# A change to a kernel

A Trainium2 kernel in raw Bass. Each change is traced through the code before it is run; then its result is given, and at the end why.

## The inputs

From the reference program:

~~~python
D_MODEL = 1024
BATCH = 1
SEQ = 512
DEPTH = 1
NSA_HEADS = 8
NSA_KV_GROUPS = 2
NSA_GROUP = NSA_HEADS // NSA_KV_GROUPS
NSA_HEAD_DIM = 64
ROPE_DIM = NSA_HEAD_DIM // 4
ROPE_THETA = 500000.0
CMP_BLOCK = 32
CMP_STRIDE = 16
CMP_HIDDEN = 256
SLC_BLOCK = 64
SLC_TOPK = 16
WINDOW = 512
Q_BLOCK = 128
RET_HEADS = 4
RET_QK_DIM = 128
RET_V_DIM = 256
RET_CHUNK = 128
RET_ROPE_THETA = 10000.0
D_FF = 2816
CONV_WIDTH = 3
EPS = 1e-6
NEG = -1e30
NSA_Q_W = NSA_HEADS * NSA_HEAD_DIM
NSA_KV_W = NSA_KV_GROUPS * NSA_HEAD_DIM
RET_QK_W = RET_HEADS * RET_QK_DIM
RET_V_W = RET_HEADS * RET_V_DIM
IN_SPLITS = (NSA_Q_W, 6 * NSA_KV_W, 3 * NSA_HEADS, RET_QK_W, RET_QK_W, RET_V_W, RET_V_W, 2 * D_MODEL)
IN_PROJ_W = sum(IN_SPLITS)
DEPTH_2 = 2
CHUNK = 64
PLE_DIM = 256
MIX_WIDTH = D_MODEL // 2
POOL_WINDOWS = (2, 4, 8, 16)
POOL_GROUPS = len(POOL_WINDOWS)
POOL_GROUP_DIM = MIX_WIDTH // POOL_GROUPS
ATTN_HEADS = 4
ATTN_HEAD_DIM = MIX_WIDTH // (2 * ATTN_HEADS)
N_BRANCHES = 3
def setup_inputs(seed=0):
    out = dict(first_inputs(seed))
    for name, value in second_inputs(seed + 1).items():
        if name != "x":
            out[name + "_2"] = value
    return out
def setup_inputs(seed=0):
    import zlib
    import numpy as np
    out = dict(_drawn_inputs(seed))
    spreads = {}
    factors = {'cmp_pe_k': 200.0,
     'cmp_pe_v': 8.0,
     'ret_gn_w': 6.121,
     'norm_ffn_w': 2.694,
     'ffn_conv_b': 4.808,
     'lam_k1_2': 5.075,
     'norm_ple_g_2': 3.775}
    for name, (base, spread) in spreads.items():
        noise = np.random.default_rng([zlib.crc32(name.encode()), seed]).standard_normal(out[name].shape)
        drawn = base * np.exp(spread * noise) if base else spread * noise
        out[name] = jnp.asarray(drawn.astype(out[name].dtype))
    for name, factor in factors.items():
        out[name] = (out[name] * factor).astype(out[name].dtype)
    return out
~~~

## The kernel

This version passes the check below. Parts that the changes do not touch are left out, as marked.

~~~python
from contextlib import ExitStack, contextmanager
import numpy as np
import concourse.bass as bass
from concourse import mybir
F32 = mybir.dt.float32
F32R = mybir.dt.float32r
ALU = mybir.AluOpType
ACT = mybir.ActivationFunctionType
AX = mybir.AxisListType
P = 128
S = 512
QT = S // P
# ... lines 13 to 19 left out
HEADS, KVG, DH = 8, 2, 64
CMP_BLOCK, CMP_STRIDE, CMP_HIDDEN = 32, 16, 256
NCMP = (S - CMP_BLOCK) // CMP_STRIDE + 1
ROPE_DIM, ROPE_THETA = DH // 4, 500000.0
RH, RDK, RDV, RET_THETA = 4, 128, 256, 10000.0
# ... lines 25 to 32 left out
CMP_UNITS = 8
RET_UNITS = 8
# ... lines 35 to 38 left out
U_CMP = NSA_UNITS
U_RET = U_CMP + CMP_UNITS
# ... lines 41 to 52 left out
C1_MIX, C1_FFN, C1_FIN, C1_GN = 0, 8, 16, 24
# ... lines 54 to 62 left out
PAR_N = max(C1_N, C2_N)
# ... lines 64 to 69 left out
N_RET, N_LAYER = 85, 308
POOLED = [1, 0, 1, 0]
SWAP_RET = [(i + 16) % 32 for i in range(32)]
class Count:
    def __init__(self, start=0):
        self.base, self.k = start, 0
    def now(self):
        return self.base + self.k
    def due(self, n=1):
        self.k += n
        return self.now()
    def up(self, n=1):
        self.k += n
        return n
@contextmanager
def repeat(eng, n, rises):
    start = [(t.base, t.k) for t, _ in rises]
    with eng.Fori(0, n) as i:
        for (t, rise), (base, k) in zip(rises, start):
            t.base, t.k = base + i * rise + k, 0
        yield i
        for m, (t, rise) in enumerate(rises):
            assert t.k == rise, (f"count {m} of the loop", t.k, rise)
    for (t, rise), (base, k) in zip(rises, start):
        t.base, t.k = base, k + n * rise
def build(nc, stream, xT, tab, decay, rope, par1, par2, pT, out):
    ctx = ExitStack()
    with ctx:
        def sb(name, shape, dt=F32):
            return ctx.enter_context(nc.sbuf_tensor(name, shape, dt))
        def sem(name):
            return ctx.enter_context(nc.semaphore(name))
        bank = [ctx.enter_context(nc.psum_tensor(f"bank{i}", [P, S], F32)) for i in range(2)]
        both = ctx.enter_context(nc.psum_tensor("both", [P, 2 * S], F32))
        bank += [both[:, 0:S], both[:, S:2 * S]]
        bank += [ctx.enter_context(nc.psum_tensor(f"bank{i}", [P, S], F32)) for i in range(4, 8)]
        scores = both[:, :].rearrange("p (e s) -> p e s", e=2)
        b_s0, b_s1, b_cmp, b_o, b_r0, b_r1 = bank[2:8]
# ... lines 108 to 112 left out
        y_hi = sb("y_hi", [P, 12, S], F32R)
        y_lo = sb("y_lo", [P, 12, S], F32R)
        h = sb("h", [P, KD, S])
        m = sb("m", [P, KD, S])
        par = sb("par", [P, PAR_N])
        cst = sb("cst", [P, K_N])
        rstd = sb("rstd", [P, S])
        ssum = sb("ssum", [P, S])
# ... lines 121 to 123 left out
        tile_c = sb("tile_c", [P, S])[:, :]
        prob = sb("prob", [P, 2, S])
        pt = sb("pt", [P, 2, S])
        small = sb("small", [P, 64])
        mix_gain = sb("mix_gain", [P, LAYERS * KD])
        work = sb("work", [P, 9 * S + 288])
# ... lines 130 to 132 left out
        tile_a, tile_b, tile_d = ta[:, 16:], tb[:, 16:], td[:, 16:]
        eps = small[:, 60:61]
        decay_t = h[:, 0:4, :]
        rope_cn, rope_sn, rope_cr, rope_sr = (h[:, 4 + i, :] for i in range(4))
        def w1(at, n):
            return work[:, at:at + n]
        k_sw = [w1(g * S, S) for g in range(KVG)]
# ... lines 140 to 146 stand in the diff
        gn = w1(at + 160, QT * 24).rearrange("p (i c) -> p i c", c=24)
        gates = small[:, 28:52].rearrange("p (i c) -> p i c", c=6)
        final_gain, start_gain, start_root = (small[:, 28 + 8 * i:36 + 8 * i] for i in range(3))
        eps_squared = small[:, 61:62]
        hid = w1(at + 256, 128).rearrange("p (k c) -> p k c", c=64)
        hidden_rows = (tile_c, tile_b)
        pc = w1(at + 384, 32)
        ptc = w1(at + 416, P)
        rq, rk = h[:, 4, :], h[:, 5, :]
        qt, q_turned = tile_d, m[:, 7, :]
        xc_hi = [y_hi[:, 2 * i:2 * i + 2, :].rearrange("p a s -> p (a s)")[:, 0:992]
# ... lines 158 to 187 left out
        y_tile_ready = sem("y_tile_ready")
# ... lines 189 to 193 left out
        to_transpose = sem("to_transpose")
        transposed = sem("transposed")
        gelu_ready = sem("gelu_ready")
        root_inverted = sem("root_inverted")
# ... lines 198 to 203 stand in the diff
        max_ready = sem("max_ready")
        exp_ready = sem("exp_ready")
        probs_ready = sem("probs_ready")
        probs_transposed = sem("probs_transposed")
        probs_copied = sem("probs_copied")
        values_added = sem("values_added")
        attention_out_read = sem("attention_out_read")
        attention_out_rounded = sem("attention_out_rounded")
        retention_input_ready = sem("retention_input_ready")
        product_ready = sem("product_ready")
        product_read = sem("product_read")
        vector_step = sem("vector_step")
# ... lines 216 to 222 left out
        def _(sp):
            sp.dma_start(par[:, 0:C1_FFN], par1[:, 0:C1_FFN]).then_inc(first_gain_landed, 16)
# ... lines 225 to 242 left out
        def _(pool):
            def lo_part(u, j):
                s, cols = conv_unit_slot(j)
                pool.wait_ge(hi_done, u + 1)
                for q in range(LO_PARTS):
                    part = slice(cols.start + q * UNIT // LO_PARTS, cols.start + (q + 1) * UNIT // LO_PARTS)
                    pool.tensor_tensor(w_lo[:, s, part], raw[:, s, part], w_hi[:, s, part],
                                       ALU.subtract).then_inc(lo_done, 1)
            with pool.Fori(0, U_RET // 4) as g:
                for j in range(4):
# ... lines 253 to 278 stand in the diff
                    lo_part(g * 4 + j, j)
            for j in range(3):
                lo_part(GROUPS * 4 + j, j)
        @block.scalar
        def _(act):
            def hi_part(u0, j):
                g4 = u0 + (j // 4) * 4
                j %= 4
                s, cols = conv_unit_slot(j)
# ... lines 288 to 290 left out
                act.activation(w_hi[:, s, cols], raw[:, s, cols], ACT.Copy).then_inc(hi_done, 1)
            def ahead(u0, j):
                hi_part(u0, j + 3)
            pre, res = Count(), Count()
            tables = Count(1)
            sump, root = Count(), Count()
            mx, ex = Count(), Count()
            gelu = Count()
            ptp, ptr, pv = Count(), Count(), Count()
            def load_table(func):
                act.wait_ge(table_loaded, tables.now())
                act.activation(small[:, 54:55], small[:, 55:56], func)\
                    .then_inc(table_loaded, tables.up())
            def tile_root(dst, src, scale, load=True, floor=eps):
                if load:
                    load_table(ACT.Sqrt)
                act.wait_ge(square_sum_done, sump.due())
                act.activation(dst, src, ACT.Sqrt, bias=floor, scale=scale)\
                    .then_inc(root_ready, root.up())
            def square(k, scale=1.0):
                act.activation(m[:, k, :], h[:, k, :], ACT.Square, scale=scale).then_inc(x_square_ready, 1)
            def operand_hi(k, gain):
                act.activation(a_hi[:, k, :], h[:, k, :], ACT.Copy, scale=gain).then_inc(hi_tile_ready, 1)
# ... lines 314 to 316 left out
            act.activation(w_hi[:, 0, 0:UNIT], raw[:, 0, 0:UNIT], ACT.Copy).then_inc(hi_done, 1)
# ... lines 318 to 322 left out
            act.dma_start(par[:, C1_FFN:C1_N], par1[:, C1_FFN:C1_N]).then_inc(parameters_landed, 16)
# ... lines 324 to 340 left out
            act.activation(gn, gn, ACT.Sigmoid).then_inc(activated, res.up())
            for j in range(CMP_UNITS):
                if j in (4, 7):
                    load_table(ACT.Gelu_apprx_tanh)
                    kv = j // 6
                    act.wait_ge(evac, U_CMP + kv * 4 + 8)
                    act.activation(hidden_rows[kv][0:KVG * NCMP, 0:CMP_HIDDEN],
                                   hidden_rows[kv][0:KVG * NCMP, 0:CMP_HIDDEN], ACT.Gelu_apprx_tanh)\
# ... lines 349 to 354 stand in the diff
                    ins = act.activation(dst, src, ACT.Exp, bias=small[:, b:b + 1], scale=last_scale,
                                         accum_out=small[:, b + 4:b + 5])
                ins.then_inc(exp_ready, ex.up())
            def copy_transposed(parts):
                act.wait_ge(values_added, pv.due())
                act.wait_ge(probs_transposed, ptp.due())
# ... lines 361 to 368 stand in the diff
                    n = (i + 1) * P
# ... lines 370 to 384 stand in the diff
            for half in range(2):
# ... lines 386 to 391 stand in the diff
                    act.wait_ge(evac, U_YB + j + 5)
                    act.activation(tile_a, tile_a, ACT.Sigmoid).then_inc(activated, res.up())
            run(U_MIX, MIX_UNITS)
            tile_root(rstd[:, :], b_r1[:, :], 1.0 / D)
            act.wait_ge(to_activate, pre.due())
            act.activation(start_root, start_root, ACT.Sqrt, bias=eps).then_inc(activated, res.up())
            act.wait_ge(activated, res.now())
# ... lines 399 to 403 left out
            for c in FFN_CHUNKS:
                with repeat(act, c // 2, [(pre, 2), (res, 2)]) as b:
                    for j in range(4):
                        ahead(b * 4 + u, j)
                        if j % 2 == 1:
                            act.wait_ge(to_activate, pre.due())
                            act.activation(tile_c, tile_c, ACT.Silu).then_inc(activated, res.up())
# ... lines 411 to 424 left out
            for layer in range(LAYERS):
                ul = layer * L_UNITS + U_L
                act.wait_ge(parameters_used, layer + 1)
                act.dma_start(par[:, 0:C2_N], par2[layer]).then_inc(parameters_landed, 16)
# ... lines 429 to 433 left out
                act.activation(lam, lam, ACT.Exp).then_inc(activated, res.up())
# ... lines 435 to 498 left out
        def _(pe):
            pe.sem_inc(unit_done, 4)
            pe.sem_inc(values_added, 1)
            a_rdy, y_rdy = Count(), Count()
            sums, sump = Count(), Count()
            tin, tout = Count(), Count()
            cx, cp = Count(), Count()
            score, prb, ptp, ptr, pv = (Count() for _ in range(5))
            ofree = Count()
            rin, rps, rfree = Count(), Count(), Count()
            def product(dst, w, rhs_hi, rhs_lo, nk, first=None, start=True, stop=True, ks=None, read=None):
                s, c0 = w
                for k in (range(nk) if ks is None else ks):
                    if first is not None:
                        first(k)
                    cols = slice(c0 + k * P, c0 + (k + 1) * P)
# ... lines 515 to 521 left out
            def unit(u0, j, lag, dsts, rhs, nk, first=None, start=True, stop=True, read=None):
                s, cols = conv_unit_slot(j)
                pe.wait_ge(lo_done, u0 * LO_PARTS + (j + 1) * LO_PARTS)
                pe.wait_ge(evac, u0 + (j + 5 - lag))
                hi, lo = rhs
# ... lines 527 to 543 left out
            def transposes(dst, src, n=QT):
                pe.wait_ge(to_transpose, tin.due())
# ... lines 546 to 564 left out
            for j in range(NSA_UNITS):
                unit(0, j, 4, [bank4(j)], a_op(), 8 if j < 11 else 1, x_tile if j == 0 else None)
                if j == 0:
                    pe.wait_ge(x_square_ready, KD)
                    pe.matmul(b_r1[:, :], ones, m[:, KD - 1, :], start=False, stop=True,
                              skip_group_check=True).then_inc(square_sum_done, sump.up())
# ... lines 571 to 576 left out
            def hidden_unit(kv, q):
                j = kv * 4 + q
                s, cols = conv_unit_slot(j)
# ... lines 580 to 597 left out
            def compress(kv):
                pe.wait_ge(hidden_ready, kv + 1)
                w2 = par[:, C1_W2 + kv * 128:C1_W2 + (kv + 1) * 128].rearrange("p (k d) -> p k d", d=DH)
                for g in range(KVG):
                    for k in range(2):
# ... lines 603 to 606 left out
                        else:
                            ins = pe.matmul(b_r1[0:NCMP, g * DH:(g + 1) * DH], hc, w2[:, k, :],
                                            start=k == 0, stop=k == 1)
                ins.then_inc(compressed, cp.up())
            pe.wait_ge(y_tile_ready, y_rdy.due())
            for q in range(4):
                hidden_unit(0, q)
            pe.wait_ge(y_tile_ready, y_rdy.due())
            for q in range(4):
                hidden_unit(1, q)
                if q == 1:
                    hidden_transposes(0)
# ... lines 619 to 629 stand in the diff
                def ret_transposes(dst, src):
                    pe.wait_ge(retention_input_ready, rin.due())
                    for a in range(QT):
                        ins = pe.transpose(dst[:, a * P:(a + 1) * P], src[:, a * P:(a + 1) * P], ident)
                    ins.then_inc(product_ready, rps.up())
                def ret_values(e, dst):
                    at = 0
                    for a in range(QT):
                        n = S - a * P
                        ins = pe.matmul(dst[:, a * P:S], rv[:, a, e * P:(e + 1) * P], rp[:, at:at + n],
                                        start=a == 0, stop=a == QT - 1, skip_group_check=True)
                        at += n
                    ins.then_inc(product_ready, rps.up())
                def attention_scores(j):
# ... lines 644 to 646 left out
                    cols = slice(i * P, (i + 1) * P)
                    pe.matmul(b_cmp[:, 0:NCMP], qt[rows, cols], kc[rows, 0:NCMP], start=True, stop=True)
                    for half, dst in enumerate((b_s0, b_s1)):
                        at = slice(half * DH, (half + 1) * DH)
                        ins = pe.matmul(dst[:, 0:n], (q_turned if half != g else qt)[at, cols],
                                        k_sw[g][at, 0:n], start=True, stop=True)
                    ins.then_inc(scores_ready, score.up())
                def attention_transposes(j):
                    pe.wait_ge(probs_ready, prb.due())
# ... lines 656 to 658 left out
                    pe.transpose(b_cmp[0:NCMP, 0:P], pc[:, 0:NCMP], ident)\
                        .then_inc(probs_transposed, ptp.up())
                def attention_values(j):
                    g, i = j // QT, j % QT
                    if i == 0:
                        pe.wait_ge(attention_out_read, ofree.due())
# ... lines 665 to 667 left out
                    for a in range(i + 1):
                        for half in range(2):
                            rows = slice(half * DH, (half + 1) * DH)
                            ins = pe.matmul(b_o[rows, col], v_sw[g][:, a, rows], pt[:, half, a * P:(a + 1) * P],
                                            start=half == 1 and a == 0, stop=a == i, skip_group_check=True)
                    ins.then_inc(values_added, pv.up())
                def retention_products(j):
                    if j == 2:
                        pe.wait_ge(retention_input_ready, rin.due())
                        ret_scores(0, b_r0)
                        ret_scores(1, b_r1)
                    if j == 3:
                        pe.wait_ge(product_read, rfree.due())
                        ret_transposes(b_r0, tile_c)
# ... lines 682 to 697 stand in the diff
                def beside(j, k):
                    if k == 3 and j > 2:
                        retention_products(j - 1)
                    if k == (5 if j % QT > 1 else 6):
                        attention_transposes(j)
                attention_scores(0)
                for j in range(RET_UNITS):
# ... lines 705 to 707 left out
                    pe.wait_ge(probs_copied, ptr.due())
                    if j < RET_UNITS - 1:
# ... lines 710 to 715 left out
            def together(u0, ways, late, rhs, nk, first, lags=()):
                hi, lo = rhs
                for part in (range(nk - late), range(nk - late, nk)):
                    for j in range(ways):
                        s, cols = conv_unit_slot(j)
# ... lines 721 to 735 left out
            pe.wait_ge(attention_out_rounded, KVG * RH)
            pairs(U_YA, YA_UNITS, y_op(8), 4)
            for j in range(YB_UNITS):
                if j == 1:
                    pe.wait_ge(y_tile_ready, y_rdy.due(RH * 2))
# ... lines 741 to 753 left out
            for layer in range(LAYERS):
# ... lines 755 to 761 left out
                def attention_scores(s):
                    hd, i = s // QT, s % QT
                    n = (i + 1) * P
                    if i == 0:
                        pe.wait_ge(retention_input_ready, rin.due())
# ... lines 767 to 770 left out
                    ins.then_inc(scores_ready, score.up())
# ... lines 772 to 815 left out
                for slot in range(16):
                    unit(ul + L_MIX, slot, 2, [bank[slot % 2][:, :]], a_op(), 8,
                         lambda k, slot=slot: mixed(slot, k))
# ... lines 819 to 850 left out
        def _(dve):
# ... lines 852 to 855 left out
            a_rdy, y_rdy = Count(), Count()
            pre, res, root = Count(), Count(), Count()
            sums = Count()
            tin, tout = Count(), Count()
            cp = Count()
            score, mx, ex, prb, pv = (Count() for _ in range(5))
            pv.k = 1
            ofree, rounded = Count(1), Count()
            rin, rps, rfree = Count(), Count(), Count()
# ... lines 865 to 938 left out
            for kv in range(2):
                scaled(tile_a, bank4(kv), 0, kv)
                t16 = tile_a.rearrange("p (c r) -> p c r", r=CMP_STRIDE)
                for g in range(KVG):
                    for par_ in range(2):
                        for half in range(2):
                            src = t16[g * DH:(g + 1) * DH, half:half + NCMP, par_::2]
# ... lines 946 to 956 left out
                V.tensor_tensor(xc_lo[kv], xc, xc_hi[kv], ALU.subtract)\
                    .then_inc(y_tile_ready, y_rdy.up())
                V.wait_ge(y_tile_ready, y_rdy.now())
# ... lines 960 to 980 left out
            def hidden_in(kv):
                arrive(U_CMP, kv * 4 + 3)
                V.tensor_copy(hidden_rows[kv][0:KVG * NCMP, 0:CMP_HIDDEN],
                              bank[kv][0:KVG * NCMP, 0:CMP_HIDDEN]).then_inc(evac, 4)
# ... lines 985 to 995 left out
            V.tensor_copy(kc[:, 0:NCMP], b_r0[:, 0:NCMP]).then_inc(vector_step, steps.up())
            hidden_out(1)
            V.wait_ge(compressed, cp.due())
            V.tensor_copy(vc[0:NCMP, :], b_r1[0:NCMP, 0:P]).then_inc(vector_step, steps.up())
            V.wait_ge(activated, res.due())
            def maxima(i, mask, scale, cmp=0):
                n = (i + 1) * P
                V.wait_ge(scores_ready, score.due())
# ... lines 1004 to 1011 left out
                V.tensor_reduce(small[:, 8 + cmp:10 + cmp], scores[:, :, 0:n], AX.X, ALU.max)\
                    .then_inc(vector_step, steps.up())
                if cmp:
                    V.tensor_reduce(small[:, 8:9], b_cmp[:, 0:NCMP], AX.X, ALU.max)\
                        .then_inc(vector_step, steps.up())
                V.wait_ge(vector_step, steps.now())
                b = 2 + cmp
                V.tensor_scalar(small[:, 0:b], small[:, 8:8 + b], -scale, None, ALU.mult)\
                    .then_inc(max_ready, mx.up())
# ... lines 1021 to 1038 stand in the diff
                maxima(j % QT, causal, DH ** -0.5, cmp=1)
            def step_probs(t, j):
                g, i = j // QT, j % QT
                n = (i + 1) * P
                V.wait_ge(exp_ready, ex.due())
                V.reciprocal(small[:, 12:15], small[:, 4:7]).then_inc(vector_step, steps.up())
                V.wait_ge(vector_step, steps.now())
                gate = [gates[:, i, 3 * g + b:3 * g + b + 1] for b in range(3)]
                V.scalar_tensor_tensor(out=pc[:, 0:NCMP], in0=pc[:, 0:NCMP], scalar=small[:, 12:13],
                                       in1=cst[:, K_CMPM + i * NCMP:K_CMPM + (i + 1) * NCMP],
                                       op0=ALU.mult, op1=ALU.mult).then_inc(vector_step, steps.up())
                V.tensor_scalar(prob[:, 0, 0:n], prob[:, 0, 0:n], small[:, 13:14], gate[1],
# ... lines 1051 to 1054 left out
                V.tensor_scalar(prob[:, 1, 0:n], prob[:, 1, 0:n], small[:, 14:15], gate[2],
                                ALU.mult, ALU.mult).then_inc(probs_ready, prb.up())
                V.wait_ge(probs_ready, prb.now())
            def unit_in(t, j):
                u0 = t * RET_UNITS + U_RET
                src = bank[j % 2][:, :]
                if j < 2:
                    rope_in(src, u0, j, SWAP_RET)
                elif j in (2, 3):
                    dst = tile_c if j == 2 else tile_b
                    scaled(dst, src, u0, j)
                    V.tensor_copy(small[:, 20:21], dst[:, 0:1])\
                        .then_inc(retention_input_ready, rin.up())
                    V.wait_ge(retention_input_ready, rin.now())
                elif j in (4, 7):
                    scaled(row_tile(m, t * 2 + (j - 4) // 3), src, u0, j)
                else:
                    scaled(rg[:, j - 5, :], src, u0, j)
            p_at = [0, 512, 896, 1152, 1280]
            def decayed(t, a, src):
                n = S - a * P
                V.wait_ge(product_ready, rps.due())
# ... lines 1077 to 1093 stand in the diff
                hi = row_tile(y_hi, t + 8)[rows, :]
                V.tensor_copy(hi, out_rows).then_inc(vector_step, steps.up())
                V.wait_ge(vector_step, steps.now())
# ... lines 1097 to 1127 stand in the diff
                    unit_in(last, 7)
                step_probs(t, j)
                if last is not None and j == 0:
                    attention_out(last, 1)
# ... lines 1132 to 1162 stand in the diff
                                               op0=ALU.mult, op1=ALU.add)\
                            .then_inc(vector_step, steps.up())
                    V.wait_ge(vector_step, steps.now())
                    V.tensor_tensor(tile_a, rq, rq, ALU.mult).then_inc(vector_step, steps.up())
                    V.tensor_tensor(ssum[:, :], rk, rk, ALU.mult).then_inc(vector_step, steps.up())
                    V.wait_ge(vector_step, steps.now())
# ... lines 1169 to 1195 stand in the diff
            for j in range(YA_UNITS):
                arrive(U_YA, j)
                for o in range(2):
                    n = 2 * j + o
                    ins = V.tensor_tensor(m[:, n, :], bank4(n), m[:, n, :], ALU.mult)
# ... lines 1201 to 1206 stand in the diff
                V.wait_ge(activated, res.due())
                arrive(U_YB, 2 * n + 1)
                leave(U_YB, 2 * n + 1, V.tensor_tensor(tile_b, bank4(2 * n + 1), tile_a, ALU.mult))
                V.tensor_tensor(m[:, n, :], m[:, n, :], tile_b, ALU.add)\
                    .then_inc(vector_step, steps.up())
                V.wait_ge(vector_step, steps.now())
                if n == 0:
                    V.wait_ge(y_tile_ready, y_rdy.now())
# ... lines 1215 to 1235 left out
            def operand_lo(layer, k, gain):
                V.wait_ge(hi_tile_ready, layer * KD + k + 1)
                V.scalar_tensor_tensor(out=a_lo[:, k, :], in0=h[:, k, :], scalar=gain, in1=a_hi[:, k, :],
                                       op0=ALU.mult, op1=ALU.subtract).then_inc(a_tile_ready, a_rdy.up())
            def add_square(layer, k):
# ... lines 1241 to 1245 left out
                if k == KD - 1:
                    ins.then_inc(squares_ready, sums.up())
                    V.wait_ge(squares_ready, sums.now())
                else:
                    ins.then_inc(vector_step, steps.up())
            V.memset(ssum[:, 0:1], 0.0).then_inc(vector_step, 1)
# ... lines 1252 to 1254 left out
            for c in FFN_CHUNKS:
                with repeat(V, c // 2, [(steps, 14), (pre, 2), (res, 2), (y_rdy, 2)]) as b:
                    for j in range(2):
# ... lines 1258 to 1278 left out
                        V.wait_ge(activated, res.due())
# ... lines 1280 to 1283 left out
                        hi = y_hi[:, bass.ds(yt, 1), :].rearrange("p a s -> p (a s)")
# ... lines 1285 to 1304 left out
            for layer in range(LAYERS):
# ... lines 1306 to 1356 left out
                def head_inverse(c, parts=2):
                    if c == 0:
                        V.wait_ge(root_ready, root.due())
                    cols = slice(c * S // parts, (c + 1) * S // parts)
# ... lines 1361 to 1383 left out
                def pooled_out(g):
                    V.wait_ge(product_ready, rps.due())
                    scale = par[:, C2_PSCALE + g:C2_PSCALE + g + 1]
# ... lines 1387 to 1487 left out
                def late_norm(n):
# ... lines 1489 to 1492 left out
                    if 15 <= n < 17:
                        cols = slice((n - 15) * S // 2, (n - 14) * S // 2)
# ... lines 1495 to 1595 left out
    half = ROPE_DIM // 2
# ... lines 1597 to 1630 left out
    for at, (k, n) in enumerate(tiles):
# ... lines 1632 to 1638 left out
def _stream(x):
    units = []
    w = x["w_in"][0]
    at = np.cumsum([0, 512, 768, 24, 512, 512, 1024, 1024, 2048])
# ... lines 1643 to 1665 left out
    up, down, t0 = x["w_ffn_up"][0], x["w_ffn_down"][0], 0
# ... lines 1667 to 1671 left out
    for i in range(LAYERS):
        w = x["w_in_2"][i]
        a, cx, cb, cc, q, k, v = (w[:, 512 * j:512 * (j + 1)] for j in range(7))
        gates = w[:, 3584:]
# ... lines 1676 to 1693 left out
    both = np.stack(units).reshape(UNITS // 2, 2, P, UNIT)
# ... lines 1695 to 1728 left out
def kernel(**inputs):
    import concourse.bacc as bacc
    from concourse.bass_utils import run_bass_kernel_spmd
    x = {name: np.asarray(a) for name, a in inputs.items()}
    cst, decay, rope = _tables()
    par1, par2 = _parameters(x)
    arrays = {
# ... lines 1736 to 1742 stand in the diff
    r = run_bass_kernel_spmd(nc, [arrays], core_ids=[0])
    got = np.asarray(r.results[0]["outT"])
    return np.ascontiguousarray(got.transpose(1, 0, 2).reshape(D, S).T).reshape(1, S, D)
~~~

## The check

Each version is built for the chip and then run in the instruction-level simulator with its race detector on. The run must end, and the outputs must be finite and agree with the reference within bounds. A version can fail by a data race, a semaphore race, a deadlock, NaN or inf, wrong values, a read of memory that it has not written, or a refusal by the build. The simulator fills memory that was never written with NaN and refuses most reads of bytes that still belong to an earlier tile.

## Change 1, to the kernel above

~~~diff
--- before.py
+++ after.py
@@ -140,7 +140,7 @@
         v_sw = [w1((2 + g) * S, S).rearrange("p (a f) -> p a f", f=P) for g in range(KVG)]
         rv = w1(4 * S, 2 * S).rearrange("p (a f) -> p a f", f=RDV)
         rp = w1(6 * S, 1280)
-        rg = rp[:, 0:2 * S].rearrange("p (e s) -> p e s", e=2)
+        rg = sb("rg", [P, 2, S])[:, :, :]
         at = 6 * S + 1280
         kc = w1(at, 32)
         vc = w1(at + 32, P)
@@ -198,6 +198,10 @@
         output_gated = sem("output_gated")
         output_scaled = sem("output_scaled")
         output_rounded = sem("output_rounded")
+        lower_half_copied = sem("lower_half_copied")
+        value_rows_copied = sem("value_rows_copied")
+        outputs_copied = sem("outputs_copied")
+        query_turned = sem("query_turned")
         hidden_ready = sem("hidden_ready")
         compressed = sem("compressed")
         scores_ready = sem("scores_ready")
@@ -253,26 +257,28 @@
                     lo_part(g * 4 + j, j)
             for j in range(3):
                 lo_part(U_RET + j, j)
-            with pool.Fori(0, RH) as t:
-                for j in range(3, RET_UNITS + 3):
-                    lo_part(t * RET_UNITS + U_RET + j, j % 4)
+            def quarters():
+                return [(e, slice(c * S // 2, (c + 1) * S // 2)) for e in range(2) for c in range(2)]
+            def gate_output(t):
                 pool.wait_ge(activated, t + 2)
                 pool.wait_ge(squares_ready, t + 1)
-                pool.tensor_tensor(rg[:, 0, :], rg[:, 0, :], rq, ALU.mult).then_inc(output_gated, 1)
-                pool.tensor_tensor(rg[:, 1, :], rg[:, 1, :], rk, ALU.mult).then_inc(output_gated, 1)
-                pool.wait_ge(output_gated, t * 2 + 2)
-                pool.tensor_tensor(rg, rg, small[:, 24:26].unsqueeze(2).to_broadcast([P, 2, S]), ALU.mult)\
-                    .then_inc(output_scaled, 1)
-                pool.wait_ge(output_scaled, t * 3 + 1)
+                for e, cols in quarters():
+                    pool.tensor_tensor(rg[:, e, cols], rg[:, e, cols], (rq, rk)[e][:, cols], ALU.mult)\
+                        .then_inc(output_gated, 1)
+            def scale_output(t):
+                pool.wait_ge(output_gated, 4 * t + 4)
                 pool.wait_ge(root_inverted, t + 1)
-                for e in range(2):
-                    pool.tensor_tensor(rg[:, e, :], rg[:, e, :], tile_c, ALU.mult)\
+                for e, cols in quarters():
+                    pool.tensor_tensor(rg[:, e, cols], rg[:, e, cols], ssum[:, cols], ALU.mult)\
                         .then_inc(output_scaled, 1)
-                pool.wait_ge(output_scaled, t * 3 + 3)
-                hi, lo = (y[:, bass.ds(t * 2, 2), :] for y in (y_hi, y_lo))
-                pool.tensor_copy(hi, rg).then_inc(output_rounded, 1)
-                pool.wait_ge(output_rounded, t + 1)
-                pool.tensor_tensor(lo, rg, hi, ALU.subtract).then_inc(y_tile_ready, 2)
+            for t in range(RH):
+                for j in range(3, RET_UNITS + 3):
+                    if j == 6 and t > 0:
+                        scale_output(t - 1)
+                    if j == 10:
+                        gate_output(t)
+                    lo_part(t * RET_UNITS + U_RET + j, j % 4)
+            scale_output(RH - 1)
             lo_part(U_YA + 3, 3)
             with pool.Fori(U_YA // 4 + 1, GROUPS) as g:
                 for j in range(4):
@@ -349,6 +355,11 @@
                         .then_inc(gelu_ready, gelu.up())
                 ahead(U_CMP, j)
             load_table(ACT.Exp)
+            def turn_query(t):
+                for g in range(KVG):
+                    act.activation(q_turned[g * DH:(g + 1) * DH, :], m[(1 - g) * DH:(2 - g) * DH, t + 3, :],
+                                   ACT.Copy).then_inc(query_turned, 1)
+            turn_query(0)
             def softmax_step(parts, last_scale):
                 act.wait_ge(max_ready, mx.due())
                 for n, (dst, src, b) in enumerate(parts):
@@ -361,8 +372,20 @@
                 for dst, src in parts:
                     ins = act.activation(dst, src, ACT.Copy)
                 ins.then_inc(probs_copied, ptr.up())
-            with repeat(act, RH, [(res, 1), (mx, 8), (ex, 8), (ptp, 8), (ptr, 8), (pv, 8),
-                                  (sump, 1), (root, 1), (tables, 2)]) as t:
+            def lower_half():
+                act.wait_ge(values_added, pv.now() + 1)
+                act.activation(tile_a[0:DH, :], b_o[DH:P, :], ACT.Copy).then_inc(lower_half_copied, 1)
+            def output_hi(t):
+                act.wait_ge(output_scaled, 4 * t + 4)
+                for e in range(2):
+                    act.activation(y_hi[:, 2 * t + e, :], rg[:, e, :], ACT.Copy, scale=small[:, 24 + e:25 + e])\
+                        .then_inc(output_rounded, 1)
+            def value_rows(e, src):
+                act.wait_ge(product_ready, rps.now())
+                act.activation(rv[:, :, e * P:(e + 1) * P], src[:, :].rearrange("p (a f) -> p a f", f=P),
+                               ACT.Copy).then_inc(value_rows_copied, 1)
+            rps = Count()
+            for t in range(RH):
                 u0 = t * RET_UNITS + U_RET
                 for j in range(RET_UNITS):
                     i = j % QT
@@ -370,15 +393,34 @@
                     softmax_step([(pc[:, 0:NCMP], b_cmp[:, 0:NCMP], 0),
                                   (prob[:, 0, 0:n], b_s0[:, 0:n], 1),
                                   (prob[:, 1, 0:n], b_s1[:, 0:n], 2)], DH ** -0.5)
+                    if j == 4 or j == 0 and t > 0:
+                        lower_half()
                     ahead(u0, j)
+                    if j == 4:
+                        rps.up(3)
+                        value_rows(0, b_r0)
+                    if j == 5:
+                        rps.up(3)
+                        value_rows(1, b_r1)
+                        if t > 0:
+                            output_hi(t - 1)
+                    if j == 6:
+                        rps.up(2)
+                        act.wait_ge(product_ready, rps.now())
+                        act.activation(rq, b_r0[:, :], ACT.Copy).then_inc(outputs_copied, 1)
+                        act.activation(rk, b_r1[:, :], ACT.Copy).then_inc(outputs_copied, 1)
+                        rps.up(1)
+                    if j == 7 and t < RH - 1:
+                        turn_query(t + 1)
                     if j == 7:
                         act.wait_ge(evac, u0 + 11)
                         act.activation(rg, rg, ACT.Silu).then_inc(activated, res.up())
                     copy_transposed([(pt[:, :, 0:n], scores[:, :, 0:n]),
                                      (ptc[0:NCMP, :], b_cmp[0:NCMP, 0:P])])
                     if j == 7:
-                        tile_root(tile_c, b_r1[:, :], 1.0 / RDV)
+                        tile_root(ssum[:, :], b_r1[:, :], 1.0 / RDV)
                         load_table(ACT.Exp)
+            lower_half()
             act.wait_ge(tables_used, 1)
             act.dma_start(h[:, :, :], xT).then_inc(x_landed, 16)
             act.wait_ge(to_activate, pre.due())
@@ -386,6 +428,7 @@
                 act.activation(m[:, 4 * half:4 * half + 4, :], m[:, 4 * half:4 * half + 4, :],
                                       ACT.Sigmoid).then_inc(activated, res.up())
             run(U_YA, YA_UNITS)
+            output_hi(RH - 1)
             for j in range(YB_UNITS):
                 ahead(U_YB, j)
                 if j % 2 == 0:
@@ -619,11 +662,10 @@
             compress(0)
             hidden_transposes(1)
             compress(1)
-            with repeat(pe, RH, [(score, 8), (prb, 8), (ptp, 8), (ptr, 8), (pv, 8), (ofree, 2),
-                                 (rin, 4), (rps, 9), (rfree, 8), (sums, 1), (sump, 1),
-                                 (tin, 1)]) as t:
+            for t in range(RH):
                 u0 = t * RET_UNITS + U_RET
                 pe.wait_ge(to_transpose, tin.due())
+                pe.wait_ge(query_turned, KVG * (t + 1))
                 def ret_scores(a, dst):
                     pe.matmul(dst[:, 0:S - a * P], rk[:, a * P:(a + 1) * P], rq[:, a * P:S],
                                      start=True, stop=True).then_inc(product_ready, rps.up())
@@ -682,16 +724,17 @@
                         pe.wait_ge(product_read, rfree.due())
                         ret_scores(2, b_r1)
                     if j == 4:
-                        pe.wait_ge(product_read, rfree.due())
+                        pe.wait_ge(value_rows_copied, 2 * t + 1)
                         ret_scores(3, b_r0)
                         pe.wait_ge(product_read, rfree.due())
                         ret_transposes(b_r1, tile_b)
                     if j == 5:
-                        pe.wait_ge(product_read, rfree.due(2))
+                        pe.wait_ge(product_read, rfree.due())
+                        pe.wait_ge(value_rows_copied, 2 * t + 2)
                         ret_values(0, b_r0)
                         ret_values(1, b_r1)
                     if j == 6:
-                        pe.wait_ge(product_read, rfree.due(2))
+                        pe.wait_ge(outputs_copied, 2 * t + 2)
                         pe.wait_ge(retention_input_ready, rin.due())
                         pe.matmul(b_r0[:, :], ones, tile_c, start=True, stop=True)\
                             .then_inc(product_ready, rps.up())
@@ -1021,18 +1064,14 @@
                 V.wait_ge(max_ready, mx.now())
             causal = cst[:, K_CAUSAL:K_CAUSAL + P]
             def row_tile(x, n):
-                return x[:, bass.ds(n, 1), :].rearrange("p a s -> p (a s)")
+                return x[:, n, :]
             def next_query(t):
-                q = row_tile(m, t + 3)
-                for g in range(KVG):
-                    V.tensor_copy(q_turned[g * DH:(g + 1) * DH, :], q[(1 - g) * DH:(2 - g) * DH, :])\
-                        .then_inc(vector_step, steps.up())
-                V.tensor_copy(qt, q).then_inc(to_transpose, tin.up())
-                V.wait_ge(vector_step, steps.now())
+                V.tensor_copy(qt, row_tile(m, t + 3)).then_inc(to_transpose, tin.up())
                 V.wait_ge(to_transpose, tin.now())
             def next_gates(t):
                 for g in range(KVG):
-                    V.tensor_copy(gates[:, :, 3 * g:3 * g + 3], gn[:, :, bass.ds(t * 3 + 12 * g, 3)])\
+                    at = 3 * t + 12 * g
+                    V.tensor_copy(gates[:, :, 3 * g:3 * g + 3], gn[:, :, at:at + 3])\
                         .then_inc(vector_step, steps.up())
                 V.wait_ge(vector_step, steps.now())
             def step_maxima(j):
@@ -1077,17 +1116,11 @@
                 V.tensor_tensor(rp[:, p_at[a]:p_at[a + 1]], src[:, 0:n], row_tile(decay_t, t)[:, 0:n],
                                 ALU.mult).then_inc(product_read, rfree.up())
                 V.wait_ge(product_read, rfree.now())
-            def value_rows(e, src):
-                V.wait_ge(product_ready, rps.due())
-                V.tensor_copy(rv[:, :, e * P:(e + 1) * P], src[:, :].rearrange("p (a f) -> p a f", f=P))\
-                    .then_inc(product_read, rfree.up())
-                V.wait_ge(product_read, rfree.now())
             def attention_out(t, g):
                 rows = slice(g * DH, (g + 1) * DH)
                 low, out_rows = tile_a[0:DH, :], tile_a[rows, :]
-                V.wait_ge(values_added, pv.due(4))
-                V.tensor_copy(low, b_o[DH:P, :]).then_inc(vector_step, steps.up())
-                V.wait_ge(vector_step, steps.now())
+                V.wait_ge(lower_half_copied, 2 * t + g + 1)
+                pv.due(4)
                 V.tensor_tensor(out_rows, b_o[0:DH, :], low, ALU.add)\
                     .then_inc(attention_out_read, ofree.up())
                 V.wait_ge(attention_out_read, ofree.now())
@@ -1097,31 +1130,35 @@
                 V.tensor_tensor(row_tile(y_lo, t + 8)[rows, :], out_rows, hi, ALU.subtract)\
                     .then_inc(attention_out_rounded, rounded.up())
                 V.wait_ge(attention_out_rounded, rounded.now())
-            def inverse_root(t, half):
-                if half == 0:
+            def inverse_root(t, quarter):
+                if quarter == 0:
                     V.wait_ge(root_ready, root.due())
-                    V.reciprocal(tile_c[:, 0:S // 2], tile_c[:, 0:S // 2])\
-                        .then_inc(vector_step, steps.up())
-                    return
-                V.wait_ge(vector_step, steps.now())
-                V.reciprocal(tile_c[:, S // 2:], tile_c[:, S // 2:]).then_inc(root_inverted, 1)
-                V.wait_ge(root_inverted, t + 1)
-                res.due()
-                y_rdy.up(2)
-            def outputs_in():
-                V.wait_ge(product_ready, rps.due(2))
-                V.tensor_copy(rq, b_r0[:, :]).then_inc(product_read, rfree.up())
-                V.wait_ge(product_read, rfree.now())
-                V.tensor_copy(rk, b_r1[:, :]).then_inc(product_read, rfree.up())
-                V.wait_ge(product_read, rfree.now())
+                cols = slice(quarter * P, (quarter + 1) * P)
+                ins = V.reciprocal(ssum[:, cols], ssum[:, cols])
+                if quarter < 3:
+                    ins.then_inc(vector_step, steps.up())
+                else:
+                    V.wait_ge(vector_step, steps.now())
+                    ins.then_inc(root_inverted, 1)
+                    V.wait_ge(root_inverted, t + 1)
+                    res.due()
+            def output_lo(t):
+                V.wait_ge(output_rounded, 2 * t + 2)
+                for e in range(2):
+                    V.scalar_tensor_tensor(out=y_lo[:, 2 * t + e, :], in0=rg[:, e, :],
+                                           scalar=small[:, 24 + e:25 + e], in1=y_hi[:, 2 * t + e, :],
+                                           op0=ALU.mult, op1=ALU.subtract).then_inc(y_tile_ready, y_rdy.up())
+                V.wait_ge(y_tile_ready, y_rdy.now())
+            def outputs_in(t):
+                V.wait_ge(outputs_copied, 2 * t + 2)
+                rps.due(2)
                 V.tensor_tensor(tile_c, rq, rk, ALU.add).then_inc(retention_input_ready, rin.up())
                 V.wait_ge(retention_input_ready, rin.now())
-            def slot(t, j, last=None):
+            def slot(t, j):
+                last = t - 1 if t > 0 else None
                 step_maxima(j)
-                if j == 7 and last is None:
+                if j == 7 and t < RH - 1:
                     next_query(t + 1)
-                if j == 3:
-                    V.wait_ge(y_tile_ready, y_rdy.now())
                 if j > 0 and j != 6:
                     unit_in(t, j - 1)
                 elif j == 0 and last is not None:
@@ -1132,31 +1169,31 @@
                 if j == 4:
                     attention_out(t, 0)
                 if last is not None and j == 1:
-                    V.wait_ge(output_gated, last * 2 + 2)
+                    V.wait_ge(output_gated, 4 * last + 4)
                 if j == 1:
                     rope_out(rq, rope_cr, rope_sr).then_inc(vector_step, steps.up())
                 if j == 2:
                     rope_out(rk, rope_cr, rope_sr).then_inc(retention_input_ready, rin.up())
                     V.wait_ge(retention_input_ready, rin.now())
-                if last is not None and j < 2:
-                    inverse_root(last, j)
                 if j == 3:
                     decayed(t, 0, b_r0)
                     decayed(t, 1, b_r1)
+                if last is not None and j < 4:
+                    inverse_root(last, j)
                 if j == 4:
-                    value_rows(0, b_r0)
+                    rps.due()
                     decayed(t, 2, b_r1)
                 if j == 5:
                     decayed(t, 3, b_r0)
-                    value_rows(1, b_r1)
+                    rps.due()
                 if j == 6:
-                    outputs_in()
+                    if last is not None:
+                        output_lo(last)
+                    outputs_in(t)
                     unit_in(t, 5)
                 if j == 7:
                     V.wait_ge(product_ready, rps.due())
-                    if last is not None:
-                        V.wait_ge(y_tile_ready, y_rdy.now())
-                    V.tensor_copy(small[:, 24:26], par[:, bass.ds(t * 2 + C1_GN, 2)])\
+                    V.tensor_copy(small[:, 24:26], par[:, C1_GN + 2 * t:C1_GN + 2 * t + 2])\
                         .then_inc(vector_step, steps.up())
                     for o in (rq, rk):
                         V.scalar_tensor_tensor(out=o, in0=b_r0[:, :], scalar=-1.0 / RDV, in1=o,
@@ -1169,27 +1206,19 @@
                     V.tensor_tensor(ssum[:, :], ssum[:, :], tile_a, ALU.add)\
                         .then_inc(squares_ready, sums.up())
                     V.wait_ge(squares_ready, sums.now())
-                    if last is None:
+                    if t < RH - 1:
                         next_gates(t + 1)
             next_query(0)
             next_gates(0)
-            for j in range(3):
-                slot(0, j)
-            with repeat(V, RH - 1, [(steps, N_RET), (score, 8), (mx, 8), (ex, 8), (prb, 8), (pv, 8),
-                                    (ofree, 2), (rounded, 2), (rin, 4), (rps, 9), (rfree, 8), (sums, 1), (root, 1),
-                                    (res, 1), (y_rdy, 2), (tin, 1)]) as t:
-                for j in range(3, 8):
+            for t in range(RH):
+                for j in range(RET_UNITS):
                     slot(t, j)
-                for j in range(3):
-                    slot(t + 1, j, t)
-            for j in range(3, 8):
-                slot(RH - 1, j, RH - 2)
             unit_in(RH - 1, 7)
             attention_out(RH - 1, 1)
             V.tensor_copy(small[:, 21:22], m[:, 7, 0:1]).then_inc(to_activate, pre.up())
-            for half in range(2):
-                inverse_root(RH - 1, half)
-            V.wait_ge(output_gated, 2 * RH)
+            for quarter in range(4):
+                inverse_root(RH - 1, quarter)
+            V.wait_ge(output_gated, 4 * RH)
             V.tensor_copy(small[:, 20:21], rq[:, 0:1]).then_inc(tables_used, 1)
             V.wait_ge(to_activate, pre.now())
             V.wait_ge(activated, res.due(2))
@@ -1201,6 +1230,7 @@
                     if o == 0:
                         ins.then_inc(vector_step, steps.up())
                 leave(U_YA, j, ins)
+            output_lo(RH - 1)
             merged = [8, 9, 10, 11, 4, 5, 6, 7]
             for n in range(KD):
                 scaled(tile_a, bank4(2 * n), U_YB, 2 * n)
@@ -1736,7 +1766,7 @@
         "stream": _stream(x), "xT": _turned(x["x"][0]), "tab": cst, "decay": decay, "rope": rope,
         "par1": par1, "par2": par2, "pT": np.stack([_turned(p[0]) for p in x["p_2"]]),
     }
-    nc = bacc.Bacc("TRN2", target_bir_lowering=False, num_devices=1)
+    nc = bacc.Bacc("TRN2", target_bir_lowering=False, num_devices=1, dynamic_dma_scratch_size=1024)
     args = [nc.dram_tensor(name, a.shape, F32, kind="ExternalInput").ap() for name, a in arrays.items()]
     out = nc.dram_tensor("outT", (P, KD, S), F32, kind="ExternalOutput").ap()
     build(nc, *args, out)
~~~

### Trace

1. Hunks in order.
- `rg` leaves `rp` and gets its own buffer [128, 2, 512] F32.
- Four new semaphores.
- Pool: the `Fori` over t becomes a Python loop. The output work is split into `gate_output` and `scale_output` in half-row pieces. The 24:26 gain and the hi/lo split leave this engine.
- Scalar: gains `turn_query`, `lower_half`, `output_hi`, `value_rows` and the copies to `rq`, `rk`. The root goes to `ssum` instead of `tile_c`.
- Tensor: loop unrolled; waits on `query_turned`, `value_rows_copied`, `outputs_copied`.
- Vector: loses those copies, gets `output_lo` and a four-part `inverse_root`; slots are unrolled.
- The DMA scratch becomes 1024.

2. Space. `rg` adds 2*512*4 = 4096 bytes per partition. The Trainium skill's SBUF page puts the usual scratch at 16 KiB per partition; here it becomes 1024, which frees 15360. The net use falls. Printed DMAs are issued on `sp` and `act`, neither of which uses the software descriptor ring.

3. `product_ready`. Tensor order per t: scores 0, 1 (1, 2); transposes of `tile_c` (3); scores 2 (4); scores 3 (5); transposes of `tile_b` (6); values (7, 8); mean (9). Scalar's `rps` is 3 at j=4, 6 at j=5, 8 at j=6, 9 afterwards. Vector uses 1, 2 at slot 3; skips 3 and waits 4 at slot 4; waits 5 and skips 6 at slot 5; skips 7, 8 at slot 6 and waits 9 at slot 7. At t=3 all carry base 27. The counts agree.

4. `product_read`. Only `decayed` still increments it: four per t. Tensor waits 1 and 2 in products 3, 3 in products 4, 4 in products 5. Total 16 on both sides after t=3. `b_r0` and `b_r1` reuse is covered by `value_rows_copied` 2t+1, 2t+2 and by `outputs_copied` 2t+2.

5. Can `lower_half` read `b_o` early? `values_added` starts with 1. At t=0, j=4, Scalar's `pv` is 4, so the wait is 5: values 0 to 3 are in. At t=1, j=0 the wait is 9, all eight values. After the loop it is 33. Vector waits `lower_half_copied` for 1, 2, ..., 8, against increments at (0,4), (1,0), (1,4), and the last after the loop. Tensor reuses `b_o` only after `attention_out_read`, which follows Vector's wait. No bank conflict arises.

6. `tile_a` is now written by Scalar. Could Vector still be using it for squares? Vector waits `squares_ready` in slot 7 before its next `step_maxima`, and Scalar's softmax at j=0 waits for that maximum. The last `lower_half` follows `tile_root`, whose `square_sum_done` follows the squares. At j=4 the rope slots 1 and 2 are over. It closes.

7. `q_turned` = `m[:, 7, :]`. `turn_query(t + 1)` at j=7 follows softmax 7, hence `scores_ready` for the last read. Tensor waits 2, 4, 6, 8. The source is `m[:, t + 4]` (4, 5, 6), while `unit_in` writes rows 2t and 2t+1: row 4 at t=2, row 6 at t=3 slot 5, both after the turning of those rows. Row 7 is written after the last scores. `turn_query(0)` reads row 3 after Scalar's wait on `evac` U_CMP + 12, past the query units; the lines that fill row 3 are left out.

8. Life of `rg`. Scalar's `output_hi(t-1)` reads it at j=5 of t, Vector's `output_lo` at slot 6, then `unit_in(t, 5)` overwrites half 0. `output_lo` waits `output_rounded` 2t for last=t-1, so Scalar's reads and Pool's writes are behind it, and its own reads end at the `y_tile_ready` wait. `rp` is written from slot 3, which no longer matters to `rg`. The gain at `small[:, 24:26]` changes only in slot 7.

9. Life of `ssum`. Scalar overwrites it after Tensor's matmul on it is done. Vector inverts quarters in slots 0 to 3. Pool multiplies before `lo_part` 6. The next Vector write is slot 7 of the same t. Does Pool's read end first? `output_scaled` 4t leads to `output_hi`, `output_rounded`, then `output_lo` in slot 6. Yes. The temporaries of `rope_in` and `rope_out` in slots 1 and 2 are in left-out lines; nothing printed puts one in `ssum`.

10. In `inverse_root` quarter 3, the `vector_step` wait stands after the reciprocal. Back to back at the end, may Pool see `root_inverted` 4 with quarter 2 unfinished? The skill's TensorE page calls the Vector queue strict FIFO, but issue order alone is weak. The printed code rests on the last increment covering earlier ones on one engine: `softmax_step` increments `exp_ready` only on its last part, and Vector reads all outputs. `evac` in the YA loop covers the first multiply likewise. The check accepts that order, so quarters 0 to 2 are covered.

11. Deadlock by new blocking. Pool stops before `lo_part` 6 until `root_inverted` t, set in slot 3; slot 3 needs Tensor unit 3 only. Pool stops before `lo_part` 10 for Silu and squares of t, which need unit 7. Scalar j=5 waits products 4 inside Tensor unit 5, which needs `decayed` 2 in slot 4. Scalar j=6 waits products 5 in unit 6, whose low part follows `scale_output`, already free. No circle.

12. `rq`, `rk`. Scalar writes them after product 8, so the score matmuls are finished. Pool's gating of t-1 ended before slot 1 writes `rq` (`output_gated` 4*last+4). The final load of `h` waits `tables_used`, after `output_gated` 16.

13. Remaining counts. `activated`: gates 1, Silu 2 to 5, sigmoids 7; Vector's `res.due()` four times, then 2, gives 7. `y_tile_ready` gets 8 from Vector, matching Tensor's `due(RH * 2)` before unit 1 of the YB loop. `output_lo(3)` waits `output_rounded` 8, issued after `run(U_YA)`; the YA evacuations precede it. Mathematically, gain times gated output times inverse root is unchanged, with hi rounded and lo the remainder of the same product.

14. Nothing found breaks. The riskiest new access is the shared `ssum`, closed by the `output_rounded` wait of `output_lo` before slot 7; the remaining doubt is in the left-out rope lines and the order in step 10. The forecast is that the version will pass.

Verdict before the run: it passes the check (chance of passing: 80 in 100).

### Result

The version passed the check.

## Why change 1 passed

A near version failed with a data race:

~~~text
PsumBankConflict: PSUM bank conflict (core 0): DVE READ(bank5) and the earlier PE WRITE(bank5) both use PSUM bank 5, partitions 0-31, and nothing orders them: the earlier instruction is PE instruction #4404 and engine DVE is only synchronized with PE instructions through #4400.
Prior Instruction I-6714 :  PE Matmult out=[dt.float32@bank5_set+384:[[512, 128], [1, 128]]] in=[dt.float32@pt_set+384:[[1024, 128], [1, 128]], dt.float32@m_set+2432:[[4096, 128], [1, 128]]] start_tensor_calc=False stop_tensor_calc=True tile_size=(128, 128) tile_position=(0, 0)  update:S[values_added]++1
[cut]
~~~

From that version to this one:

~~~diff
--- before.py
+++ after.py
@@ -1121,4 +1121,5 @@
                 low, out_rows = tile_a[0:DH, :], tile_a[rows, :]
                 V.wait_ge(lower_half_copied, 2 * t + g + 1)
+                pv.due(4)
                 V.tensor_tensor(out_rows, b_o[0:DH, :], low, ALU.add)\
                     .then_inc(attention_out_read, ofree.up())
~~~

The place most easily broken is Vector's own count of `values_added`. `attention_out` no longer waits on that semaphore; it waits on `lower_half_copied`, and `lower_half` on Scalar has itself waited on `values_added`. The semaphore still rises on Tensor: `pe.sem_inc(values_added, 1)`, then 32 increments (4 trips of 8), 33 in all. Vector starts at `pv.k = 1`. The bare `pv.due(4)` runs eight times, adds 32 and also ends at 33, without waiting.

The near version differs only by lacking that line, so its count leaves the retention loop at 1. The message names a Tensor write to bank 5, which is `b_o`. Its operands are `pt_set+384` and `m_set+2432`, that is row 4, column 384 of `m`, with 128 output partitions. The printed `attention_values` takes `v_sw` from `work` and writes 64 rows, so the named write is likely in the layer loop. Vector's waits on `values_added` there would be 32 too low and pass before the matmul ends. Those lines are left out, and the message does not say which Vector read is meant.

The rule comes from the code and the message: a count kept while building, by which later code waits again, must advance with the increments of its semaphore, even where its wait is dropped. The PSUM page of the Trainium skill independently forbids two engines on one bank and quadrant at once.

The trace in hindsight. The forecast was right. Step 5 decided the local reads of `b_o`: its thresholds 5, 9 and 33 recount correctly, as do Vector's waits 1 to 8. It followed Scalar's count only. Neither it nor step 13, headed "Remaining counts", mentions Vector's `pv.due(4)`, the line that the near run shows to be needed by later code. Step 14 named `ssum` as riskiest instead. Step 7 (filling of row 3) and step 9 (rope temporaries) rested on left-out lines. Step 10 inferred from passing code that the last increment covers earlier work on the engine. The pass settles these three for the simulator; a chip run is not run.

To carry over. When a change replaces a wait on a counted semaphore by a wait on another engine's signal, check that the old builder count still advances with the semaphore and matches it where later code resumes waiting on it.
